# A change to a kernel

A Trainium2 kernel in Tile. Each change is traced through the code before it is run; then its result is given, and at the end why.

## The inputs

From the reference program:

~~~python
D_MODEL = 1024
BATCH = 1
SEQ = 2048
DEPTH = 1
DEC_BATCH = 1
DEC_SEQ = 32
PAST_LEN = 256
CHUNK = 64
Q_BLOCK = 128
MIX_WIDTH = D_MODEL
A_WIDTH = MIX_WIDTH // 2
B_WIDTH = MIX_WIDTH - A_WIDTH
A_HEADS = 4
A_DK = A_WIDTH // A_HEADS
A_DV = A_WIDTH // A_HEADS
B_HEADS = 8
B_DH = B_WIDTH // B_HEADS
D_FF = 4 * D_MODEL
EPS = 1e-6
SPLITS = [A_WIDTH, 2 * A_WIDTH, 3 * A_WIDTH, 4 * A_WIDTH,
          4 * A_WIDTH + B_WIDTH, 4 * A_WIDTH + 2 * B_WIDTH, 4 * A_WIDTH + 3 * B_WIDTH]
IN_COLS = 4 * A_WIDTH + 3 * B_WIDTH + B_HEADS
kernel_name = 'hymba_hgrn2_fox_streaming_step'
_drawn_inputs = setup_inputs
def setup_inputs(seed: int = 0) -> dict:
    key = jax.random.key(seed)
    ks = jax.random.split(key, 20)
    nrm = jax.random.normal
    f32 = jnp.float32
    return {
        'x_prompt': nrm(ks[0], (BATCH, SEQ, D_MODEL), f32),
        'x_sample': nrm(ks[1], (DEC_BATCH, DEC_SEQ, D_MODEL), f32),
        'cache_fox_k': nrm(ks[2], (DEPTH, DEC_BATCH, PAST_LEN, B_HEADS, B_DH), f32),
        'cache_fox_v': nrm(ks[3], (DEPTH, DEC_BATCH, PAST_LEN, B_HEADS, B_DH), f32),
        'cache_fox_logf': jax.nn.log_sigmoid(2.0 + nrm(ks[4], (DEPTH, DEC_BATCH, PAST_LEN, B_HEADS), f32)),
        'state_hgrn': 0.5 * nrm(ks[5], (DEPTH, DEC_BATCH, A_HEADS, A_DK, A_DV), f32),
        'norm1': 1.0 + 0.05 * nrm(ks[6], (DEPTH, D_MODEL), f32),
        'w_in': nrm(ks[7], (DEPTH, D_MODEL, IN_COLS), f32) * D_MODEL ** -0.5,
        'b_fox_f': 2.0 + 0.1 * nrm(ks[8], (DEPTH, B_HEADS), f32),
        'q_norm_gain': 1.0 + 0.05 * nrm(ks[9], (DEPTH, B_DH), f32),
        'k_norm_gain': 1.0 + 0.05 * nrm(ks[10], (DEPTH, B_DH), f32),
        'hgrn_lb_logits': 0.1 * nrm(ks[11], (DEPTH + 1, A_WIDTH), f32),
        'hgrn_out_norm': 1.0 + 0.05 * nrm(ks[12], (DEPTH, A_WIDTH), f32),
        'w_out': nrm(ks[13], (DEPTH, MIX_WIDTH, D_MODEL), f32) * MIX_WIDTH ** -0.5,
        'norm2': 1.0 + 0.05 * nrm(ks[14], (DEPTH, D_MODEL), f32),
        'w_up': nrm(ks[15], (DEPTH, D_MODEL, D_FF), f32) * D_MODEL ** -0.5,
        'w_down': nrm(ks[16], (DEPTH, D_FF, D_MODEL), f32) * D_FF ** -0.5,
    }
def setup_inputs(seed=0):
    import zlib
    import numpy as np
    out = dict(_drawn_inputs(seed))
    spreads = {}
    factors = {'cache_fox_logf': 2.709, 'q_norm_gain': 4.83, 'hgrn_out_norm': 2.832}
    for name, (base, spread) in spreads.items():
        noise = np.random.default_rng([zlib.crc32(name.encode()), seed]).standard_normal(out[name].shape)
        drawn = base * np.exp(spread * noise) if base else spread * noise
        out[name] = __import__('jax').numpy.asarray(drawn.astype(out[name].dtype))
    for name, factor in factors.items():
        out[name] = (out[name] * factor).astype(out[name].dtype)
    return out
~~~

## The kernel

This version passes the check below. Parts that the changes do not touch are left out, as marked.

~~~python
import heapq
from contextlib import ExitStack
import concourse.bass as bass
import concourse.tile as tile
from concourse import mybir
from concourse.masks import make_identity
from concourse._compat import with_exitstack
F32 = mybir.dt.float32
F32R = mybir.dt.float32r
BF16 = mybir.dt.bfloat16
U32 = mybir.dt.uint32
AF = mybir.ActivationFunctionType
ALU = mybir.AluOpType
AX = mybir.AxisListType
PSUM = bass.MemoryType.PSUM
DRAM = bass.MemoryType.DRAM
P = 128
D = 1024
KT = D // P
T = 2048
TS = 32
PAST = 256
NK = PAST + TS
HB = 8
DH = 64
HA = 4
CH = 64
FF = 4096
EPS = 1e-6
NEG = -1.0e30
SQ = 2
QN = [544 if q == SQ else 512 for q in range(4)]
QCH = [[(0, 272), (272, 272)] if q == SQ else [(0, 512)] for q in range(4)]
QT = [[(0, 128), (128, 128), (256, 128), (384, 128)] + ([(512, 32)] if q == SQ else []) for q in range(4)]
class Flow:
    def __init__(self):
        self.t = 0.0
        self.n = 0
        self.q = []
    def spawn(self, gen, lat=0.0):
        self.n += 1
        heapq.heappush(self.q, (self.t + lat, self.n, gen))
    def step(self):
        due, n, gen = heapq.heappop(self.q)
        self.t = max(self.t, due)
        lat = next(gen, None)
        if lat is not None:
            heapq.heappush(self.q, (self.t + lat, n, gen))
    def pump(self):
        while self.q and self.q[0][0] <= self.t:
            self.step()
    def until(self, cond):
        while not cond():
            self.step()
    def dense(self, *gens):
        for g in gens:
            for _ in g:
                self.pump()
# ... lines 59 to 66 left out
):
# ... lines 68 to 70 left out
    KLAT, QLAT, HLAT, SL = 9.0, 8.0, 7.0, 4.5
    BLAT, TLAT, MLAT = 7.5, 1.2, 4.0
    PACE = [2.0, 2.0, 2.6, 3.5]
    AT = 9
    def mm(out, lhsT, rhs, start, stop):
        n = rhs.free_size()
        if rhs.dtype == F32:
            flow.t += max(n, 32) * 4 * 0.00042
        else:
            flow.t += n * 0.00042 if n >= 256 else 0.213
        pe.matmul(out, lhsT, rhs, start=start, stop=stop)
    def tp(out, in_, idn):
        flow.t += 0.109
        pe.transpose(out, in_, idn)
# ... lines 85 to 93 left out
    dram = ctx.enter_context(tc.tile_pool(name="dram", bufs=1, space=DRAM))
    const = ctx.enter_context(tc.tile_pool(name="const", bufs=1))
    acts = ctx.enter_context(tc.tile_pool(name="acts", bufs=2))
    wpool = ctx.enter_context(tc.tile_pool(name="wpool", bufs=2))
    rows = ctx.enter_context(tc.tile_pool(name="rows", bufs=2))
    small = ctx.enter_context(tc.tile_pool(name="small", bufs=4))
    att = ctx.enter_context(tc.tile_pool(name="att", bufs=2))
    ps_x = ctx.enter_context(tc.tile_pool(name="ps_x", bufs=3, space=PSUM))
    ps_o = ctx.enter_context(tc.tile_pool(name="ps_o", bufs=1, space=PSUM))
    ps_stack = ExitStack()
    ps_mm = ps_stack.enter_context(tc.tile_pool(name="ps_mm", bufs=2, space=PSUM))
    ps_tr = ps_stack.enter_context(tc.tile_pool(name="ps_tr", bufs=2, space=PSUM))
    KS = dram.tile([HB, P, T], F32, name="KS")
    QS = dram.tile([HB, P, T], F32, name="QS")
    VS = dram.tile([T, HB, P], F32, name="VS")
    NC = dram.tile([HB, 2, T], F32, name="NC")
    MTH = dram.tile([D, T + TS], F32, name="MTH")
    MTL = dram.tile([D, T + TS], F32, name="MTL")
    X2 = dram.tile([544, D], F32, name="X2")
    KSS = dram.tile([TS, HB * DH], F32, name="KSS")
    QSS = dram.tile([HB * DH, TS], F32, name="QSS")
    VSS = dram.tile([TS, HB * DH], F32, name="VSS")
    NCS = dram.tile([HB, NK], F32, name="NCS")
    act.preload_act_table_set("natural_log_exp_and_others")
    identr = const.tile([P, P], F32R, name="identr")
    ident = identr.bitcast(F32)
    id0 = rows.tile([P, P], F32, tag="id0", name="id0", bufs=1)
    make_identity(nc, id0)
    dve.tensor_copy(identr, id0)
    phalf = const.tile([P, 8], F32, name="phalf")
    pool.memset(phalf, -0.5)
    def rstd(out, ss, n, cnt):
        pool.tensor_scalar(out, ss, 1.0 / cnt, EPS, op0=ALU.mult, op1=ALU.add)
        pool.tensor_tensor(out, out, phalf[0:out.shape[0], 0:n], op=ALU.pow)
    def load_w(src, kt, ncols, pfx):
        raw = wpool.tile([P, kt, ncols], F32, tag="wraw", name=f"wr{pfx}", bufs=2)
        sp.dma_start(raw, src.rearrange("(k p) c -> p k c", p=P))
        hi = wpool.tile([P, kt, ncols], F32R, tag="whi", name=f"wh{pfx}")
        act.copy(hi, raw)
        lo = wpool.tile([P, kt, ncols], F32R, tag="wlo", name=f"wl{pfx}")
        pool.tensor_tensor(lo, raw, hi.bitcast(F32), op=ALU.subtract)
        return hi, lo
    def mm3(out, wh, wl, ah, al, kts):
        n = len(kts)
        for i, (kw, ka) in enumerate(kts):
            if i:
                yield
            mm(out, wh(kw), ah(ka), start=(i == 0), stop=False)
            mm(out, wh(kw), al(ka), start=False, stop=False)
            mm(out, wl(kw), ah(ka), start=False, stop=(i == n - 1))
    uid = [0]
    def nid():
        uid[0] += 1
        return uid[0]
    def new_acts(q):
        n = QN[q]
        u = nid()
        hi = acts.tile([P, KT, n], F32R, tag="ahi", name=f"ahi{u}")
        lo = acts.tile([P, KT, n], F32R, tag="alo", name=f"alo{u}")
        return hi, lo
    def to_acts(row, w, hi, lo, t0):
        for g in range(row.shape[1] // 512):
            tr = ps_tr.tile([P, 4, P], F32, tag="tr", name=f"ta{nid()}")
            for j in range(4):
                kt = 4 * g + j
                tp(tr[:, j, 0:w], row[0:w, kt * P:(kt + 1) * P], ident[0:w, 0:w])
            act.copy(hi[:, 4 * g:4 * g + 4, t0:t0 + w], tr[:, :, 0:w])
            dve.tensor_tensor(lo[:, 4 * g:4 * g + 4, t0:t0 + w], tr[:, :, 0:w],
                              hi.bitcast(F32)[:, 4 * g:4 * g + 4, t0:t0 + w], op=ALU.subtract)
            yield TLAT
    def tok_rows(pr, sm, q, t0, w):
        if t0 < 512:
            return pr[q * 512 + t0:q * 512 + t0 + w, :]
        return sm[0:w, :]
    def load_gain(src):
        gb = const.tile([P, D], F32, tag="gbc", name=f"gbc{nid()}")
        sp.dma_start(gb, src.partition_broadcast(P))
        return gb
    row_use = []
    gains = []
    def build(q, done, gb, getrow, src=None, first=False):
# ... lines 175 to 178 left out
        if first:
            src = acts.tile([P, 4, D], F32, tag="ahi", name="stage")
# ... lines 181 to 185 left out
        def prep(t0, w):
            if src is not None and t0 < 512:
                x = src[:, t0 // P, :]
                row = x if first else rows.tile([P, D], F32, tag="row", name=f"row{nid()}")
            else:
                row = rows.tile([P, D], F32, tag="row", name=f"row{nid()}")
                x = row
                sp.dma_start(row[0:w, :], getrow(q, t0, w))
            ss = small.tile([P, 2], F32, tag="ss", name=f"ss{nid()}")
            for g in range(2):
                junk = rows.tile([P, 512], BF16, tag="junk", name=f"junk{nid()}", bufs=1)
                act.activation(junk[0:w, :], x[0:w, 512 * g:512 * g + 512], AF.Square,
                               accum_out=ss[0:w, g:g + 1])
            r = small.tile([P, 1], F32, tag="rs", name=f"rs{nid()}")
# ... lines 200 to 215 left out
    def load_mix(q, M):
        hi, lo = new_acts(q)
        for g in range(4):
            for dst, src in ((hi, MTH), (lo, MTL)):
                d = dst.bitcast(F32)[:, 2 * g:2 * g + 2, :]
                m = src[256 * g:256 * g + 256, :].rearrange("(k p) t -> p k t", p=P)
                sp.dma_start(d[:, :, 0:512], m[:, :, q * 512:(q + 1) * 512])
                if q == SQ:
                    sp.dma_start(d[:, :, 512:544], m[:, :, T:T + TS])
                yield MLAT
        M[q] = (hi, lo)
    def inv_norm(ss, cnt):
        t = tt([P, 544])[:, 0:ss.free_size()]
        act.activation(t, ss, AF.Ln, scale=1.0 / cnt, bias=epsc)
        act.activation(t, t, AF.Exp, scale=-0.5)
        return t
    def squares(x):
        n = x.free_size()
        sq = tt([P, 544])[:, 0:n]
        pool.tensor_tensor(sq, x, x, op=ALU.mult)
        sh = tt([P, 544], F32R)[:, 0:n]
        act.copy(sh, sq)
        sl = tt([P, 544], F32R)[:, 0:n]
        pool.tensor_tensor(sl, sq, sh.bitcast(F32), op=ALU.subtract)
        return sh, sl
    tmp_stack = ExitStack()
    tmp = tmp_stack.enter_context(tc.tile_pool(name="tmp", bufs=12))
    def tt(shape, dt=F32, tag="t", bufs=None):
        return tmp.tile(shape, dt, tag=tag, name=f"{tag}{nid()}", bufs=bufs)
    def strip(col, A, qs, evac):
        hi, lo = load_w(w_in[:, col:col + P], KT, P, nid())
        for q in qs:
            ah, al = A[q]
            for c0, n in QCH[q]:
                ps = ps_mm.tile([P, 512], F32, tag="mm", name=f"mm{nid()}")
# ... lines 251 to 259 left out
    def fox_gate(A, qs):
        wf = tmp.tile([P, KT, HB], F32, tag="wf", name=f"wf{nid()}", bufs=1)
        sp.dma_start(wf, w_in[:, 3584:3592].rearrange("(k p) c -> p k c", p=P))
        w2 = tmp.tile([P, KT, 40], F32R, tag="w2", name=f"w2{nid()}", bufs=1)
        dve.tensor_scalar(w2, ones[:, 0:40].unsqueeze(1).to_broadcast([P, KT, 40]), 0.0, None, op0=ALU.mult)
        dve.tensor_copy(w2[:, :, 0:8], wf)
        dve.tensor_tensor(w2[:, :, 32:40], wf, w2.bitcast(F32)[:, :, 0:8], op=ALU.subtract)
        for q in qs:
            ah, al = A[q]
            z = tt([HB, 544])
            for c0, n in QCH[q]:
                ps = ps_mm.tile([P, 512], F32, tag="mm", name=f"mm{nid()}")
# ... lines 272 to 278 left out
    def gate_tail(q, z):
            nt = len(QT[q])
            tr = ps_tr.tile([P, 8, HB], F32, tag="tr", name=f"tg{nid()}")
            for i, (t0, w) in enumerate(QT[q]):
                tp(tr[0:w, i, :], z[:, t0:t0 + w], ident[0:HB, 0:HB])
            X = small.tile([P, 5, HB], F32, tag="lx", name=f"lx{nid()}", bufs=1)
            Y = small.tile([P, 5, HB], F32, tag="ly", name=f"ly{nid()}", bufs=1)
            U = small.tile([P, 5, HB], F32, tag="lu", name=f"lu{nid()}", bufs=1)
            E = small.tile([P, 5, HB], F32, tag="le", name=f"le{nid()}", bufs=1)
            parts = [(P, 0, 4)] + ([(TS, 4, 1)] if nt == 5 else [])
            for w, a, m in parts:
# ... lines 290 to 297 left out
                ez = small.tile([P, 5, HB], F32, tag="lz", name=f"lz{nid()}", bufs=1)[s]
# ... lines 299 to 304 left out
                dve.tensor_scalar(x_, x_, 0.0, None, op0=ALU.min)
                dve.tensor_tensor(x_, x_, e_, op=ALU.subtract)
            sp.dma_start(nlp[q * 512:(q + 1) * 512, :].rearrange("(t p) h -> p t h", p=P), X[:, 0:4, :])
            yield 6.0
            lt = ps_tr.tile([HB, 512], F32, tag="tr", name=f"tl{nid()}")
# ... lines 310 to 317 left out
            cprev[0] = small.tile([HB, 1], F32, tag="cl", name=f"cl{nid()}", bufs=2)
# ... lines 319 to 322 left out
            dve.scalar_tensor_tensor(out=cl[:, 0:512], in0=c[:, 0:512], scalar=-1.0,
                                     in1=ch.bitcast(F32)[:, 0:512], op0=ALU.mult, op1=ALU.subtract)
            sp.dma_start(NC[:, 0, q * 512:(q + 1) * 512], ch.bitcast(F32)[:, 0:512])
            sp.dma_start(NC[:, 1, q * 512:(q + 1) * 512], cl.bitcast(F32)[:, 0:512])
            if nt == 5:
                sp.dma_start(nls, X[0:TS, 4, :])
                cg = small.tile([P, 2, HB], F32, tag="cg", name="cg", bufs=1)
                sp.dma_start(cg, cache_logf[0, 0].rearrange("(t p) h -> p t h", p=P))
                st = ps_tr.tile([HB, 512], F32, tag="tr", name=f"tl{nid()}")
# ... lines 332 to 343 left out
    def fox_k(A, qs, s):
        bufs = {}
        def evac(q, c0, n, ps):
            if c0 == 0:
                bufs[q] = tt([P, 544])
            act.copy(bufs[q][:, c0:c0 + n], ps[:, 0:n])
            if c0 + n == QN[q]:
                return finish(q, bufs[q])
        def norm(q, tr, w, m):
            g = 2 * m
            sq = tt([P, 544])[0:w, 0:m * P]
            act.activation(sq, tr, AF.Square)
            kn = tt([P, 544])[0:w, 0:m * P]
            act.copy(kn, tr)
            ss = small.tile([P, 8], F32, tag="kss", name=f"kss{nid()}")[0:w, 0:g]
            dve.tensor_reduce(out=ss, in_=sq.rearrange("p (g d) -> p g d", d=DH), axis=AX.X, op=ALU.add)
            r = small.tile([P, 8], F32, tag="krs", name=f"krs{nid()}")[0:w, 0:g]
# ... lines 361 to 365 left out
        def finish(q, z):
            tr = ps_tr.tile([P, 512], F32, tag="tr", name=f"tk{nid()}")
# ... lines 368 to 373 left out
            tb = ps_tr.tile([P, 512], F32, tag="tr", name=f"tk{nid()}")
# ... lines 375 to 378 left out
            lo = tt([P, 544], F32R)
            dve.tensor_tensor(lo[:, 0:512], tb, hi.bitcast(F32)[:, 0:512], op=ALU.subtract)
            store_pair(KS, q, s, lo, hi)
            fox_done[q] += 1
            if QN[q] > 512:
                yield 1.0
                tr = ps_tr.tile([P, 512], F32, tag="tr", name=f"tk{nid()}")
# ... lines 386 to 391 left out
    def store_pair(S, q, s, first, second):
        cols = slice(q * 512, (q + 1) * 512)
        for e in range(2):
            h = 2 * s + e
            sp.dma_start(S[h, 0:64, cols], first.bitcast(F32)[64 * e:64 * e + 64, 0:512])
            sp.dma_start(S[h, 64:128, cols], second.bitcast(F32)[64 * e:64 * e + 64, 0:512])
    def fox_q(A, qs, s):
        bufs = {}
        def evac(q, c0, n, ps):
            if c0 == 0:
                bufs[q] = tt([P, 544])
            act.copy(bufs[q][:, c0:c0 + n], ps[:, 0:n])
            if c0 + n == QN[q]:
                return finish(q, bufs[q])
        def norm(z, sh, sl):
            n = z.free_size()
            ss = ps_tr.tile([P, 512], F32, tag="tr", name=f"tq{nid()}")
            mm(ss[:, 0:n], two, sh, start=True, stop=False)
            mm(ss[:, 0:n], two, sl, start=False, stop=True)
            r = inv_norm(ss[:, 0:n], DH)
            dve.scalar_tensor_tensor(out=z, in0=z, scalar=qg, in1=r, op0=ALU.mult, op1=ALU.mult)
        def finish(q, z):
# ... lines 414 to 419 left out
            lo = tt([P, 544], F32R)
            dve.tensor_tensor(lo[:, 0:512], z[:, 0:512], hi.bitcast(F32)[:, 0:512], op=ALU.subtract)
            store_pair(QS, q, s, hi, lo)
            fox_done[q] += 1
# ... lines 424 to 428 left out
    def fox_v(A, qs, s):
        bufs = {}
        def evac(q, c0, n, ps):
            if c0 == 0:
                bufs[q] = tt([P, 544])
            act.copy(bufs[q][:, c0:c0 + n], ps[:, 0:n])
            if c0 + n == QN[q]:
                return finish(q, bufs[q])
        def finish(q, z):
            tr = ps_tr.tile([P, 512], F32, tag="tr", name=f"tv{nid()}")
# ... lines 439 to 445 left out
            for e in range(2):
                hl = tt([P, 544], F32R)
                o4 = hl[:, 0:512].rearrange("p (t x d) -> p t x d", x=2, d=DH)
                dve.tensor_copy(o4[:, :, 0, :], v4[:, :, e, :])
                dve.tensor_tensor(o4[:, :, 1, :], v4[:, :, e, :], o4.bitcast(F32)[:, :, 0, :], op=ALU.subtract)
                sp.dma_start(VS[q * 512:(q + 1) * 512, 2 * s + e, :].rearrange("(t p) c -> p t c", p=P),
                             hl.bitcast(F32)[:, 0:512].rearrange("p (t c) -> p t c", c=P))
            fox_done[q] += 1
            yield 0.5
            if QN[q] > 512:
                tr = ps_tr.tile([P, 512], F32, tag="tr", name=f"tv{nid()}")
# ... lines 457 to 463 left out
    FOX_N = [25 if q == SQ else 13 for q in range(4)]
    def fox(A, qs):
        yield from fox_gate(A, qs)
        for s in range(4):
            yield from fox_k(A, qs, s)
            yield from fox_v(A, qs, s)
            yield from fox_q(A, qs, s)
# ... lines 471 to 476 left out
    MIX_N = [HA + HB + 1 if q == SQ else HA + HB for q in range(4)]
    def c3(a):
        return a.rearrange("p (c s) -> p c s", s=CH)
    def hgrn(A, qs, h):
        st = {q: {} for q in qs}
        if S_cur[h] is None:
            S_cur[h] = tmp.tile([P, P], F32, tag=f"S{h}", name=f"S{h}i", bufs=2)
            dve.memset(S_cur[h], 0.0)
        def evac_f(q, c0, n, ps):
# ... lines 486 to 502 left out
            cols = small.tile([P, 3, 9], F32, tag="hc", name=f"hc{nid()}", bufs=4)
            b3 = c3(b[:, 0:512])
            dve.tensor_copy(cols[:, 0, 0:8], b3[:, :, 32])
            dve.tensor_tensor(cols[:, 1, 0:8], b3[:, :, 63], b3[:, :, 32], op=ALU.subtract)
            dve.tensor_copy(cols[:, 2, 0:8], b3[:, :, 63])
            if n > 512:
                dve.tensor_copy(cols[:, 0, 8:9], b[:, 528:529])
                dve.tensor_tensor(cols[:, 1, 8:9], b[:, 543:544], b[:, 528:529], op=ALU.subtract)
                dve.tensor_copy(cols[:, 2, 8:9], b[:, 543:544])
            nco = 9 if n > 512 else 8
            t = e
            dve.tensor_tensor(c3(t[:, 0:512]), b3, cols[:, 0, 0:8].unsqueeze(2).to_broadcast([P, 8, CH]),
                              op=ALU.subtract)
            if n > 512:
                dve.tensor_scalar(t[:, 512:n], b[:, 512:n], cols[:, 0, 8:9], None, op0=ALU.subtract)
            ec = small.tile([P, 3, 9], F32, tag="he", name=f"he{nid()}", bufs=4)
            act.activation(ec[:, :, 0:nco], cols[:, :, 0:nco], AF.Exp)
# ... lines 520 to 525 left out
        def evac_q(q, c0, n, ps):
# ... lines 527 to 534 left out
            EL = ec[:, 2, 0:8].rearrange("p (i two) -> p i two", two=2)
            cc = small.tile([P, 4, 8], F32, tag="hcc", name=f"hcc{nid()}", bufs=4)
# ... lines 537 to 546 left out
            QE = tt([P, 544])
            dve.tensor_tensor(c3(QE[:, 0:512]), c3(qr[:, 0:512]),
                              cc[:, 0, :].unsqueeze(2).to_broadcast([P, 8, CH]), op=ALU.mult)
            QX = tt([P, 4, CH], tag="qx", bufs=2)
# ... lines 551 to 556 left out
        def q_tail(q, d, qr, kr, QE, QX, K2, ec, dec):
# ... lines 558 to 562 left out
            ap = ps_x.tile([P, 4, P], F32, tag="x", name=f"xa{nid()}")
# ... lines 564 to 572 left out
            kp = ps_tr.tile([P, 4, P], F32, tag="tr", name=f"th{nid()}")
# ... lines 574 to 577 left out
            if n > 512:
                yield 0.5
                qt, ktl = qr[:, 512:544], kr[:, 512:544]
                ap = ps_x.tile([P, 512], F32, tag="x", name=f"xa{nid()}")
# ... lines 582 to 587 left out
                kp = ps_tr.tile([P, 512], F32, tag="tr", name=f"th{nid()}")
# ... lines 589 to 593 left out
        def evac_i(q, c0, n, ps):
            d = st[q]
            if c0 == 0:
                d["z"] = tt([P, 544])
            z = d["z"]
            act.copy(z[:, c0:c0 + n], ps[:, 0:n])
            if c0 + n < QN[q]:
                return None
            return i_tail(q, d, z)
        def i_tail(q, d, z):
            vp = ps_tr.tile([P, 4, P], F32, tag="tr", name=f"th{nid()}")
# ... lines 605 to 613 left out
            up = ps_x.tile([P, 4, P], F32, tag="x", name=f"xu{nid()}")
# ... lines 615 to 619 left out
            op = ps_x.tile([P, 4, P], F32, tag="x", name=f"xo{nid()}")
            QE, at, dec = d["QE"], d["at"], d["dec"]
            for i in range(4):
                mm(op[:, i, :], S_cur[h], QE[:, i * P:(i + 1) * P], start=True, stop=False)
                mm(op[:, i, :], v[:, i, :], at[:, i, :], start=False, stop=True)
                sn = tmp.tile([P, P], F32, tag=f"S{h}", name=f"S{h}_{nid()}", bufs=2)
# ... lines 626 to 635 left out
            if QN[q] > 512:
                yield 0.5
                ec = d["ec"]
                vp = ps_tr.tile([P, 512], F32, tag="tr", name=f"th{nid()}")
# ... lines 640 to 645 left out
                xp_ = ps_x.tile([P, 512], F32, tag="x", name=f"xu{nid()}")
# ... lines 647 to 658 left out
            for c0, w in ((0, 512), (512, TS))[0:1 + (n > 512)]:
                c = slice(c0, c0 + w)
                ss = ps_tr.tile([P, 512], F32, tag="tr", name=f"th{nid()}")
# ... lines 662 to 683 left out
        def g_tail(q, d, g):
# ... lines 685 to 692 left out
            ml = tt([P, 544], F32R)[:, 0:n]
            dve.tensor_tensor(ml, o, mh.bitcast(F32), op=ALU.subtract)
            for dst, src in ((MTH, mh), (MTL, ml)):
                sp.dma_start(dst[h * P:(h + 1) * P, q * 512:(q + 1) * 512], src.bitcast(F32)[:, 0:512])
# ... lines 697 to 700 left out
        def scan():
            yield from strip(512 + h * P, A, qs, evac_f)
            yield from strip(h * P, A, qs, evac_q)
            yield from strip(1024 + h * P, A, qs, evac_i)
        return scan(), strip(1536 + h * P, A, qs, evac_g)
    cnt = {"kb0": 0, "kb1": 0, "qc": 0}
    def att_load_q(h, qb):
        qA = att.tile([P, 512], F32R, tag="qA", name=f"qA{nid()}")
        sp.dma_start(qA.bitcast(F32), QS[h, :, qb * 512:(qb + 1) * 512])
        i = cnt["qc"] % 2
        cnt["qc"] += 1
        qC = qCs[i]
        sp.dma_start(qC.bitcast(F32)[0:64, :], QS[h, 0:64, qb * 512:(qb + 1) * 512])
        return qA, qC, mpads[i]
    def att_load_kb(h, kb, w):
        kB = kBs[2 * w + cnt[f"kb{w}"] % 2]
        cnt[f"kb{w}"] += 1
        sp.dma_start(kB.bitcast(F32)[0:64, :], KS[h, 64:128, kb * 512:(kb + 1) * 512])
        sp.dma_start(kB.bitcast(F32)[64:66, :], NC[h, :, kb * 512:(kb + 1) * 512])
        return kB
    def att_max(h, qb, qC, mpad):
        mc = small.tile([P, 4, 4], F32, tag="mc", name=f"mc{nid()}", bufs=2)
        for kb in range(qb + 1):
            kB = att_load_kb(h, kb, 0)
            for j in range(4):
                n = 512 if kb < qb else max(256, P * (j + 1))
                mx = ps_x.tile([P, 512], F32, tag="x", name=f"mx{nid()}")
                mm(mx[:, 0:n], qC[0:96, j * P:(j + 1) * P], kB[0:96, 0:n], start=True, stop=True)
                if kb == qb:
                    dve.tensor_tensor(mx[:, j * P:n], mx[:, j * P:n], wq[:, 0:n - j * P], op=ALU.add)
                dve.tensor_reduce(out=mc[:, j, kb:kb + 1], in_=mx[:, 0:n], axis=AX.X, op=ALU.max)
                yield
        nm = small.tile([P, 4], F32, tag="nm", name=f"nm{nid()}", bufs=2)
        dve.tensor_reduce(out=nm, in_=mc[:, :, 0:qb + 1], axis=AX.X, op=ALU.max, negate=True)
        dve.tensor_copy(mpad[:, :, 0], nm)
        dve.tensor_tensor(mpad[:, :, 1], nm, mpad.bitcast(F32)[:, :, 0], op=ALU.subtract)
        yield
        yield
        mt = ps_tr.tile([P, 4, P], F32R, tag="tr", name=f"mt{nid()}")
# ... lines 740 to 743 left out
    def att_main(h, qb, qA, qC):
        ot = ps_o.tile([P, 512], F32, tag="ot", name=f"ot{nid()}")
        acc = att.tile([P, 512], F32, tag="acc", name=f"acc{nid()}")
        last = 4 * qb + 3
        pvs = []
        for kb in range(qb + 1):
            kB = att_load_kb(h, kb, 1)
            kA = att.tile([P, 512], F32R, tag="kA", name=f"kA{nid()}")
            sp.dma_start(kA.bitcast(F32), KS[h, :, kb * 512:(kb + 1) * 512])
            V = att.tile([P, 4, P], F32R, tag="V", name=f"V{nid()}")
# ... lines 754 to 756 left out
            for i in range(4):
# ... lines 758 to 760 left out
                st = ps_x.tile([P, 512], F32, tag="x", name=f"st{nid()}")
# ... lines 762 to 769 left out
                ph = att.tile([P, 512], F32R, tag="ph", name=f"ph{nid()}", bufs=LAG + 1)
                act.copy(ph[:, off:], st[:, off:])
                pl = att.tile([P, 512], F32R, tag="pl", name=f"pl{nid()}", bufs=LAG + 1)
                dve.tensor_tensor(pl[:, off:], st[:, off:], ph.bitcast(F32)[:, off:], op=ALU.subtract)
                if kt == 0:
                    dve.tensor_copy(acc, st)
                else:
                    dve.tensor_tensor(acc[:, off:], acc[:, off:], st[:, off:], op=ALU.add)
                def pv(V=V, i=i, ph=ph, pl=pl, off=off, kt=kt):
                    mm(ot[:, off:], V[:, i, :], ph[:, off:], start=(kt == 0), stop=False)
                    mm(ot[:, off:], V[:, i, :], pl[:, off:], start=False, stop=(kt == last))
                pvs.append(pv)
                yield pace[0]
        for pv in pvs:
            pv()
            yield pace[0] / 2
        flow.spawn(att_end(h, qb, ot, acc), 0.0)
    def att_end(h, qb, ot, acc):
        r_ = slice(64 * (h % 2), 64 * (h % 2) + 64)
        ah = att.tile([P, 512], F32R, tag="ph", name=f"ach{nid()}", bufs=LAG + 1)
        act.copy(ah, acc)
        al = att.tile([P, 512], F32R, tag="pl", name=f"acl{nid()}", bufs=LAG + 1)
        dve.tensor_tensor(al, acc, ah.bitcast(F32), op=ALU.subtract)
        os = att.tile([P, 512], F32, tag="os", name=f"os{nid()}", bufs=1)
        act.copy(os[r_, :], ot[0:64, :])
        dve.tensor_tensor(os[r_, :], os[r_, :], ot[64:128, :], op=ALU.add)
        yield 2.0
        rs = ps_x.tile([P, 512], F32, tag="x", name=f"rs{nid()}")
        mm(rs, sel[:, h % 2, :], ah, start=True, stop=False)
        mm(rs, sel[:, h % 2, :], al, start=False, stop=True)
        act.activation(acc[r_, :], rs[r_, :], AF.Ln)
        act.activation(acc[r_, :], acc[r_, :], AF.Exp, scale=-1.0)
        dve.tensor_tensor(os[r_, :], os[r_, :], acc[r_, :], op=ALU.mult)
        mh = att.tile([P, 512], F32R, tag="ph", name=f"mh{nid()}", bufs=LAG + 1)
        act.copy(mh[r_, :], os[r_, :])
        ml = att.tile([P, 512], F32R, tag="pl", name=f"ml{nid()}", bufs=LAG + 1)
        dve.tensor_tensor(ml[r_, :], os[r_, :], mh.bitcast(F32)[r_, :], op=ALU.subtract)
        cols = slice(qb * 512, (qb + 1) * 512)
        f = slice(512 + h * DH, 512 + (h + 1) * DH)
        sp.dma_start(MTH[f, cols], mh.bitcast(F32)[r_, :])
        sp.dma_start(MTL[f, cols], ml.bitcast(F32)[r_, :])
        mix_done[qb] += 1
        att_done[qb] += 1
    LAG = 2
    pace = [0.0]
    def attention(units, each):
        h, qb = units[0]
        qA, qC, mpad = att_load_q(h, qb)
        yield 3.0
        for _ in att_max(h, qb, qC, mpad):
            yield 0.6
        for i, (h, qb) in enumerate(units):
            pace[0] = each[qb]
            nx = None
            if i + 1 < len(units):
                h1, qb1 = units[i + 1]
                n = att_load_q(h1, qb1)
                nx = att_max(h1, qb1, n[1], n[2])
                steps, have = 4 * (qb1 + 1) + 4, 0
            m, tot = 0, 4 * (qb + 1)
            for lat in att_main(h, qb, qA, qC):
                m += 1
                yield lat / 2
                while nx is not None and have < steps * m // (tot + 1):
                    have += 1
                    if next(nx, -1) is None:
                        yield 0.3
                yield lat / 2
            if nx is not None:
                for _ in nx:
                    yield 0.6
                qA, qC, mpad = n
    sample_done = []
    def sample_attention():
        ck = cache_k[0, 0].rearrange("(t p) h d -> p t (h d)", p=P)
        cv = cache_v[0, 0].rearrange("(t p) h d -> p t (h d)", p=P)
        for hp in range(4):
            c = slice(hp * P, (hp + 1) * P)
            kc = tt([P, 2, P], tag="kc", bufs=1)
            sp.dma_start(kc, ck[:, :, c])
            vc = tt([P, 2, P], tag="vc", bufs=1)
            sp.dma_start(vc, cv[:, :, c])
            kv = tt([TS, 2, P], tag="kv", bufs=1)
            for i, src in enumerate((KSS, VSS)):
                sp.dma_start(kv[:, i, :], src[:, c])
            om = tt([TS, P], tag="om", bufs=1)
            for e in range(2):
                h = 2 * hp + e
                hc = slice(e * DH, (e + 1) * DH)
                kT = tt([65, 320], tag="kT", bufs=1)
                sp.dma_start(kT[64:65, 0:NK], NCS[h:h + 1, :])
                dve.memset(kT[64:65, NK:320], 1.0)
                sp.dma_start(kT[0:DH, NK:320], QSS[h * DH:(h + 1) * DH, :])
                yield 3.0
                tr = ps_tr.tile([P, 512], F32, tag="tr", name=f"ts{nid()}")
                for t in range(2):
                    tp(tr[0:DH, t * P:(t + 1) * P], kc[:, t, hc], ident)
                tp(tr[0:DH, 256:288], kv[:, 0, hc], ident[0:TS, 0:TS])
                act.copy(kT[0:DH, 0:NK], tr[0:DH, 0:NK])
                yield 1.0
                sps = ps_x.tile([P, 512], F32, tag="x", name=f"sx{nid()}")
                mm(sps[0:TS, 0:NK], kT[:, NK:320], kT[:, 0:NK], start=True, stop=True)
                dve.tensor_tensor(sps[0:TS, PAST:NK], sps[0:TS, PAST:NK], wq[0:TS, 0:TS], op=ALU.add)
                nm = small.tile([P, 1], F32, tag="snm", name=f"snm{nid()}")
                dve.tensor_reduce(out=nm[0:TS], in_=sps[0:TS, 0:NK], axis=AX.X, op=ALU.max, negate=True)
                p = tt([TS, NK], tag="sp", bufs=1)
                l = small.tile([P, 1], F32, tag="sl", name=f"sl{nid()}")
                act.activation(p, sps[0:TS, 0:NK], AF.Exp, bias=nm[0:TS], accum_out=l[0:TS])
                dve.reciprocal(l[0:TS], l[0:TS])
                yield 3.0
                pt = ps_tr.tile([P, 512], F32, tag="tr", name=f"ts{nid()}")
                for t in range(2):
                    tp(pt[:, t * TS:(t + 1) * TS], p[:, t * P:(t + 1) * P], ident[0:TS, 0:TS])
                tp(pt[0:TS, 64:96], p[:, PAST:NK], ident[0:TS, 0:TS])
                pT = tt([P, 96], tag="pT", bufs=1)
                act.copy(pT[:, 0:64], pt[:, 0:64])
                act.copy(pT[0:TS, 64:96], pt[0:TS, 64:96])
                yield 1.2
                ov = ps_x.tile([P, 512], F32, tag="x", name=f"so{nid()}")
                mm(ov[0:TS, 0:DH], pT[:, 0:TS], vc[:, 0, hc], start=True, stop=False)
                mm(ov[0:TS, 0:DH], pT[:, TS:2 * TS], vc[:, 1, hc], start=False, stop=False)
                mm(ov[0:TS, 0:DH], pT[0:TS, 64:96], kv[:, 1, hc], start=False, stop=True)
                dve.tensor_scalar(om[:, hc], ov[0:TS, 0:DH], l[0:TS], None, op0=ALU.mult)
            yield 0.5
            tr = ps_tr.tile([P, 512], F32, tag="tr", name=f"ts{nid()}")
            tp(tr[:, 0:TS], om, ident[0:TS, 0:TS])
            mh = tt([P, TS], F32R, tag="smh", bufs=1)
            act.copy(mh, tr[:, 0:TS])
            ml = tt([P, TS], F32R, tag="sml", bufs=1)
            dve.tensor_tensor(ml, tr[:, 0:TS], mh.bitcast(F32), op=ALU.subtract)
            f = slice(512 + hp * P, 512 + (hp + 1) * P)
            sp.dma_start(MTH[f, T:T + TS], mh.bitcast(F32))
            sp.dma_start(MTL[f, T:T + TS], ml.bitcast(F32))
        mix_done[SQ] += 1
        sample_done.append(1)
    out_done = [0] * 4
    y_done = [0] * 4
    def acc_tile(ffp):
        return ffp.tile([P, 4352], F32, tag="acc", name=f"acc{nid()}")
    def by_tokens(a):
        return a[:, 0:4 * D].rearrange("p (t c) -> p t c", c=D)
    def load_x(q, X, ffp):
        X[q] = by_tokens(acc_tile(ffp))
        for hf in range(2):
            for t in range(4):
                c = slice(512 * hf, 512 * hf + 512)
                sp.dma_start(X[q][:, t, c], xp[q * 512 + t * P:q * 512 + (t + 1) * P, c])
                yield MLAT
    def add_tokens(acc, ah, al, w, evac=None):
        for hf in range(2):
            c = slice(512 * hf, 512 * hf + 512)
            hi, lo = load_w(w[:, c], 2, 512, nid())
            for t in range(4):
                ts = slice(t * P, (t + 1) * P)
                ps = ps_mm.tile([P, 512], F32, tag="mm", name=f"mm{nid()}")
                yield from mm3(ps, lambda k: ah(k)[:, ts], lambda k: al(k)[:, ts],
                               lambda k: hi[:, k, :], lambda k: lo[:, k, :], [(0, 0), (1, 1)])
                dve.tensor_tensor(acc[:, t, c], acc[:, t, c], ps, op=ALU.add)
                if evac is not None:
                    flow.spawn(evac(t, c), 1.5)
                yield
    def out_proj(q, M, X, ffp):
        mh, ml = M[q]
        if q != SQ:
            for g in range(KT // 2):
                yield from add_tokens(X[q], lambda k: mh[:, 2 * g + k, :], lambda k: ml[:, 2 * g + k, :],
                                      w_out[256 * g:256 * g + 256, :])
            out_done[q] = KT
            return
        for s in range(KT):
            cs = slice(s * P, (s + 1) * P)
            hi, lo = load_w(w_out[:, cs], KT, P, nid())
            ob = ffp.tile([P, 544], F32, tag="r", name=f"ob{nid()}", bufs=1)
            xt = ffp.tile([TS, P], F32, tag="xs", name=f"xs{nid()}", bufs=2)
            sp.dma_start(xt, xs[:, cs])
            for c0, n in QCH[q]:
                ps = ps_mm.tile([P, 512], F32, tag="mm", name=f"mm{nid()}")
                yield from mm3(ps[:, 0:n], lambda k: hi[:, k, :], lambda k: lo[:, k, :],
                               lambda k: mh[:, k, c0:c0 + n], lambda k: ml[:, k, c0:c0 + n],
                               [(k, k) for k in range(KT)])
                act.copy(ob[:, c0:c0 + n], ps[:, 0:n])
                yield
            flow.spawn(out_tail(q, cs, X[q], xt, ob), 0.8)
    def out_tail(q, cs, x2, xt, ob):
        tr = ps_tr.tile([P, 4, P], F32, tag="tr", name=f"tx{nid()}")
        for i in range(4):
            tp(tr[:, i, :], ob[:, i * P:(i + 1) * P], ident)
        dve.tensor_tensor(x2[:, :, cs], x2[:, :, cs], tr, op=ALU.add)
        sp.dma_start(X2[0:512, cs].rearrange("(t p) c -> p t c", p=P), x2[:, :, cs])
        tr = ps_tr.tile([P, 4, P], F32, tag="tr", name=f"tx{nid()}")
        tp(tr[0:TS, 0, :], ob[:, 512:544], ident)
        dve.tensor_tensor(xt, xt, tr[0:TS, 0, :], op=ALU.add)
        sp.dma_start(X2[512:544, cs], xt)
        out_done[q] += 1
        yield 0.1
    GS = 2
    NG = FF // (GS * P)
    def ffn(q, H, X, ffp, inner=None, at=None):
        hh, hl = H[q]
        yac = []
        def up(f, us):
            hi, lo = load_w(w_up[:, f * P:(f + 1) * P], KT, P, nid())
            uh = ffp.tile([P, 544], F32R, tag="uh", name=f"uh{nid()}", bufs=GS + 1)
            ul = ffp.tile([P, 544], F32R, tag="ul", name=f"ul{nid()}", bufs=GS + 1)
            for c0, n in QCH[q]:
                ps = ps_mm.tile([P, 512], F32, tag="mm", name=f"mm{nid()}")
                yield from mm3(ps[:, 0:n], lambda k: hi[:, k, :], lambda k: lo[:, k, :],
                               lambda k: hh[:, k, c0:c0 + n], lambda k: hl[:, k, c0:c0 + n],
                               [(k, k) for k in range(KT)])
                r = ffp.tile([P, 544], F32, tag="r", name=f"r{nid()}", bufs=1)
                act.activation(r[:, 0:n], ps[:, 0:n], AF.Relu)
                dve.tensor_tensor(r[:, 0:n], r[:, 0:n], r[:, 0:n], op=ALU.mult)
                act.copy(uh[:, c0:c0 + n], r[:, 0:n])
                dve.tensor_tensor(ul[:, c0:c0 + n], r[:, 0:n], uh.bitcast(F32)[:, c0:c0 + n], op=ALU.subtract)
                yield
            us.append((uh, ul))
        def store(t, c):
            r0 = q * 512 + t * P
            sp.dma_start(yp[r0:r0 + P, c], X[q][:, t, c])
            y_done[q] += 1
            yield 0.1
        def down(g, us):
            w = w_down[g * GS * P:(g + 1) * GS * P, :]
            if q != SQ:
                yield from add_tokens(X[q], lambda k: us[k][0], lambda k: us[k][1], w,
                                      store if g == NG - 1 else None)
                return
            if g == 0:
                yac.append(acc_tile(ffp).rearrange("p (d n) -> p d n", n=544))
            for hf in range(2):
                hi, lo = load_w(w[:, 512 * hf:512 * hf + 512], GS, 512, nid())
                for e in range(4):
                    ws = slice(e * P, (e + 1) * P)
                    for c0, n in QCH[q]:
                        ps = ps_mm.tile([P, 512], F32, tag="mm", name=f"mm{nid()}")
                        yield from mm3(ps[:, 0:n], lambda k: hi[:, k, ws], lambda k: lo[:, k, ws],
                                       lambda k: us[k][0][:, c0:c0 + n], lambda k: us[k][1][:, c0:c0 + n],
                                       [(k, k) for k in range(GS)])
                        ya = yac[0][:, 4 * hf + e, c0:c0 + n]
                        if g == 0:
                            dve.tensor_copy(ya, ps[:, 0:n])
                        else:
                            dve.tensor_tensor(ya, ya, ps[:, 0:n], op=ALU.add)
                        yield
        prev = None
        for g in range(NG):
            us = []
            for f in range(GS):
                yield from up(g * GS + f, us)
                if f == 0 and prev is not None:
                    yield from down(g - 1, prev)
            prev = us
            if g == at:
                yield from inner()
        yield from down(NG - 1, prev)
        if q == SQ:
            flow.spawn(y_tail(q, yac[0], ffp), 2.0)
    def y_tail(q, yac, ffp):
        for dt in range(KT):
            cs = slice(dt * P, (dt + 1) * P)
            xt = rows.tile([P, D], F32, tag="row", name=f"xy{nid()}")[:, 0:640].rearrange("p (t c) -> p t c", c=P)
            sp.dma_start(xt[:, 0:4, :], X2[0:512, cs].rearrange("(t p) c -> p t c", p=P))
            sp.dma_start(xt[0:TS, 4, :], X2[512:544, cs])
            yield 5.0
            tr = ps_tr.tile([P, 4, P], F32, tag="tr", name=f"ty{nid()}")
            for j in range(4):
                tp(tr[:, j, :], yac[:, dt, j * P:(j + 1) * P], ident)
            dve.tensor_tensor(xt[:, 0:4, :], xt[:, 0:4, :], tr, op=ALU.add)
            sp.dma_start(yp[q * 512:(q + 1) * 512, cs].rearrange("(t p) c -> p t c", p=P), xt[:, 0:4, :])
            tr = ps_tr.tile([P, 4, P], F32, tag="tr", name=f"ty{nid()}")
            tp(tr[0:TS, 0, :], yac[:, dt, 512:544], ident)
            dve.tensor_tensor(xt[0:TS, 4, :], xt[0:TS, 4, :], tr[0:TS, 0, :], op=ALU.add)
            sp.dma_start(ys[:, cs], xt[0:TS, 4, :])
            yield 5.0
    A, M, H = {}, {}, {}
    def xrow(q, t0, w):
        return tok_rows(xp, xs, q, t0, w)
    def x2row(q, t0, w):
        return X2[t0:t0 + w, :]
    def after(cond, make):
        while not cond():
            yield 0.5
        yield from make()
    def start(cond, make):
        flow.spawn(after(cond, make))
    def heads(qs, hs, late=False):
        gates = []
        for h in hs:
            scan, g = hgrn(A, qs, h)
            yield from scan
            if not late:
                yield from g
            else:
                gates.append(g)
        for g in gates:
            yield from g
    flow.spawn(build(0, A, None, xrow, None, True))
    flow.until(lambda: 0 in A)
    zero = tt([P, 544])[:, 0:512]
    dve.memset(zero, 0.0)
    wq = const.tile([P, 256], F32, name="wq")
    pool.affine_select(out=wq, in_=zero[:, 0:256], compare_op=ALU.is_ge, fill=NEG, base=0,
                       pattern=[[-1, 256]], channel_multiplier=1)
    wk = const.tile([P, 256], F32, name="wk")
    pool.affine_select(out=wk, in_=zero[:, 0:256], compare_op=ALU.is_ge, fill=NEG, base=-128,
                       pattern=[[1, 256]], channel_multiplier=-1)
    ones = tmp.tile([P, P], F32, name="ones", tag="ones", bufs=1)
    dve.memset(ones, 1.0)
    tri = tmp.tile([P, P], F32, name="tri", tag="tri", bufs=1)
    pool.affine_select(out=tri, in_=ones, compare_op=ALU.is_ge, fill=0.0, base=0,
                       pattern=[[1, P]], channel_multiplier=-1)
    sel = const.tile([P, 2, P], F32R, name="sel")
    dve.tensor_copy(sel, zero[:, 0:256].rearrange("p (e m) -> p e m", e=2))
    for e in range(2):
        dve.tensor_copy(sel[:, e, 64 * e:64 * e + 64], ones[:, 0:64])
    kg = tmp.tile([P, DH], F32, name="kg", tag="kg", bufs=1)
    sp.dma_start(kg, k_gain[0].partition_broadcast(P))
    qg = const.tile([P, 1], F32, name="qg")
    for e in range(2):
        sp.dma_start(qg[64 * e:64 * e + 64, :], q_gain[0].rearrange("(p o) -> p o", o=1))
    dve.tensor_scalar(qg, qg, float(DH) ** -0.5, None, op0=ALU.mult)
    epsc = const.tile([P, 1], F32, name="epsc")
    dve.memset(epsc, EPS)
    oner = tmp.tile([P, P], F32R, name="oner", tag="oner", bufs=1)
    dve.tensor_copy(oner, ones)
    two = tmp.tile([P, P], F32R, name="two", tag="two", bufs=1)
    for e in range(2):
        dve.tensor_copy(two[64 * e:64 * e + 64, :], sel.bitcast(F32)[64 * e:64 * e + 64, e, :])
    bfox = const.tile([P, HB], F32, name="bfox")
    sp.dma_start(bfox, b_fox_f[0].partition_broadcast(P))
    og = const.tile([P, HA], F32, name="og")
    sp.dma_start(og, out_norm[0].rearrange("(h p) -> p h", p=P))
    lbl = const.tile([P, 2, HA], F32, name="lbl")
    sp.dma_start(lbl, lb_logits.rearrange("r (h p) -> p r h", p=P))
    lmx = const.tile([P, HA], F32, name="lmx")
    dve.tensor_tensor(lmx, lbl[:, 0, :], lbl[:, 1, :], op=ALU.max)
    lex = const.tile([P, 2, HA], F32, name="lex")
    for r in range(2):
        dve.tensor_tensor(lex[:, r, :], lbl[:, r, :], lmx, op=ALU.subtract)
    act.activation(lex, lex, AF.Exp)
    dve.tensor_tensor(lmx, lex[:, 0, :], lex[:, 1, :], op=ALU.add)
    dve.reciprocal(lmx, lmx)
    lb = const.tile([P, HA], F32, name="lb")
    dve.tensor_tensor(lb, lex[:, 0, :], lmx, op=ALU.mult)
    oml = const.tile([P, HA], F32, name="oml")
    dve.tensor_scalar(oml, lb, -1.0, 1.0, op0=ALU.mult, op1=ALU.add)
    kBs = []
    for i in range(4):
        t = const.tile([98, 512], F32R, name=f"kB{i}")
        dve.tensor_copy(t[64:98, :], zero[64:98, :])
        dve.tensor_copy(t[96:98, :].rearrange("p (a b) -> p a b", b=P),
                        ones[96:98, :].unsqueeze(1).to_broadcast([2, 4, P]))
        kBs.append(t)
    qCs = []
    for i in range(2):
        t = const.tile([98, 512], F32R, name=f"qC{i}")
        dve.tensor_copy(t[64:98, :], zero[64:98, :])
        dve.tensor_copy(t[64:66, :].rearrange("p (a b) -> p a b", b=P),
                        ones[64:66, :].unsqueeze(1).to_broadcast([2, 4, P]))
        qCs.append(t)
    mpads = []
    for i in range(2):
        mpads.append(const.tile([P, 4, 2], F32R, name=f"mpad{i}"))
    smask = tmp.tile([P, 544], F32, tag="smask", name="smask", bufs=1)
    dve.memset(smask, 1.0)
    dve.memset(smask[:, 0:512].rearrange("p (c s) -> p c s", s=CH)[:, :, 0], 0.0)
    dve.memset(smask[:, 512:513], 0.0)
    ATs = []
    for i in range(2):
        t = tmp.tile([P, 4, P], F32, tag=f"AT{i}", name=f"AT{i}", bufs=1)
        dve.memset(t, 0.0)
        ATs.append(t)
    gb1 = gains[0]
    flow.spawn(build(1, A, gb1, xrow))
    flow.dense(fox(A, (0,)))
    flow.until(lambda: 1 in A)
    flow.dense(fox(A, (1,)))
    start(lambda: fox_done[0] == FOX_N[0] and fox_done[1] == FOX_N[1],
          lambda: attention([(h, qb) for qb in (0, 1) for h in range(HB)], PACE))
    flow.dense(heads((0, 1), (0, 1)), heads((0,), (2, 3)))
    flow.spawn(build(2, A, gb1, xrow))
    flow.dense(heads((1,), (2, 3)))
    flow.until(lambda: 2 in A)
    flow.spawn(build(3, A, gb1, xrow))
    flow.dense(fox(A, (2,)))
    flow.until(lambda: 3 in A)
    flow.dense(fox(A, (3,)))
    start(lambda: fox_done[2] == FOX_N[2] and fox_done[3] == FOX_N[3] and att_done[1] == HB,
          lambda: attention([(h, qb) for qb in (2, 3) for h in range(HB)], PACE))
    start(lambda: fox_done[SQ] == FOX_N[SQ], sample_attention)
    flow.dense(heads((2, 3), (0, 1)), heads((2,), (2, 3)))
    start(lambda: mix_done[0] == MIX_N[0], lambda: load_mix(0, M))
    flow.dense(heads((3,), (2, 3), True))
    flow.until(lambda: all(g == HA for g in hg_done) and sample_done)
    tmp_stack.close()
    ps_stack.close()
    ps_mm = ctx.enter_context(tc.tile_pool(name="ps_mm2", bufs=3, space=PSUM))
    ps_tr = ctx.enter_context(tc.tile_pool(name="ps_tr2", bufs=1, space=PSUM))
    ffp = ctx.enter_context(tc.tile_pool(name="ffp", bufs=2))
    gb2 = load_gain(norm2[0])
    X = {}
    def mix(q):
        start(lambda: mix_done[q] == MIX_N[q], lambda: load_mix(q, M))
    def out_then_norm(q):
        flow.until(lambda: q in M)
        yield from out_proj(q, M, X, ffp)
        start(lambda: out_done[q] == KT, lambda: build(q, H, gb2, x2row, X[q]))
    for _ in load_x(0, X, ffp):
        pass
    flow.spawn(load_x(1, X, ffp))
    mix(1)
    flow.dense(out_then_norm(0))
    flow.dense(out_then_norm(1))
    flow.until(lambda: 0 in H)
    flow.dense(ffn(0, H, X, ffp))
    flow.until(lambda: 1 in H and y_done[0] == 8)
    mix(2)
    flow.spawn(load_x(2, X, ffp), 20.0)
    flow.dense(ffn(1, H, X, ffp, lambda: out_then_norm(2), AT))
    flow.until(lambda: 2 in H and y_done[1] == 8)
    mix(3)
    flow.spawn(load_x(3, X, ffp), 20.0)
    flow.dense(ffn(2, H, X, ffp, lambda: out_then_norm(3), AT))
    flow.until(lambda: 3 in H)
    flow.dense(ffn(3, H, X, ffp))
    flow.until(lambda: not flow.q)
_INS = ['x_prompt', 'x_sample', 'cache_fox_k', 'cache_fox_v', 'cache_fox_logf', 'state_hgrn',
        'norm1', 'w_in', 'b_fox_f', 'q_norm_gain', 'k_norm_gain', 'hgrn_lb_logits', 'hgrn_out_norm',
        'w_out', 'norm2', 'w_up', 'w_down']
_OUTS = [((1, 2048, 1024), 'float32'), ((1, 32, 1024), 'float32'),
# ... lines 1200 to 1203 left out
def kernel(**inputs):
# ... lines 1205 to 1211 left out
    for name in _INS:
        a = _np.ascontiguousarray(inputs[name])
        arrays[f"in_{name}_dram"] = a
        args.append(nc.dram_tensor(f"in_{name}_dram", a.shape, _mybir.dt.from_np(a.dtype), kind="ExternalInput").ap())
    for i, (shape, dtype) in enumerate(_OUTS):
        dt = _mybir.dt.from_np(_np.dtype(dtype))
        args.append(nc.dram_tensor(f"out_{i}_dram", shape, dt, kind="ExternalOutput").ap())
# ... lines 1219 to 1223 left out
~~~

## The check

Each version is built for the chip and then run in the instruction-level simulator with its race detector on. The run must end, and the outputs must be finite and agree with the reference within bounds. A version can fail by a data race, a semaphore race, a deadlock, NaN or inf, wrong values, a read of memory that it has not written, or a refusal by the build. The simulator fills memory that was never written with NaN and refuses most reads of bytes that still belong to an earlier tile. Tile gives a tile its slot at its first write; tiles of one tag take their slots in the order in which the code first writes them, while other ready work may be reordered; a deadlock over slots is found when the kernel is built.

## Change 1, to the kernel above

~~~diff
--- before.py
+++ after.py
@@ -976,11 +976,12 @@
                 yield from mm3(ps[:, 0:n], lambda k: hi[:, k, :], lambda k: lo[:, k, :],
                                lambda k: hh[:, k, c0:c0 + n], lambda k: hl[:, k, c0:c0 + n],
                                [(k, k) for k in range(KT)])
-                r = ffp.tile([P, 544], F32, tag="r", name=f"r{nid()}", bufs=1)
-                act.activation(r[:, 0:n], ps[:, 0:n], AF.Relu)
-                dve.tensor_tensor(r[:, 0:n], r[:, 0:n], r[:, 0:n], op=ALU.mult)
-                act.copy(uh[:, c0:c0 + n], r[:, 0:n])
-                dve.tensor_tensor(ul[:, c0:c0 + n], r[:, 0:n], uh.bitcast(F32)[:, c0:c0 + n], op=ALU.subtract)
+                z = ps[:, 0:n]
+                r = ffp.tile([P, 544], F32, tag="r", name=f"r{nid()}", bufs=1)[:, 0:n]
+                act.activation(r, z, AF.Relu)
+                dve.tensor_tensor(z, z, r, op=ALU.mult)
+                act.activation(uh[:, c0:c0 + n], r, AF.Square)
+                dve.tensor_tensor(ul[:, c0:c0 + n], z, uh.bitcast(F32)[:, c0:c0 + n], op=ALU.subtract)
                 yield
             us.append((uh, ul))
         def store(t, c):
~~~

### Trace

1. The diff has one hunk, inside `up` in `ffn`.
 - `z = ps[:, 0:n]` names the PSUM tile just accumulated (pool `ps_mm2`, tag "mm", 3 banks).
 - `r` keeps tag "r" in `ffp`, bufs=1, [P, 544] F32, and is now sliced at creation to n columns.
 - Relu reads `z` and writes `r`, as before.
 - The DVE product is `z*r`, written into PSUM over `z`; it was `r*r` in SBUF.
 - `uh` comes from ACT `Square(r)` instead of a copy of the squared `r`.
 - `ul` is `z - uh`, with `z` read from PSUM.

2. Values. For a positive pre-activation a = 1.5: `r` = 1.5, `z` becomes 2.25, `uh` = Square(1.5) stored as F32R, and `ul` = 2.25 - `uh`. For a = -2: `r` = 0, `z` = -0.0, `uh` = 0 and `ul` is a zero. Does a different rounding on ScalarE break the split? No: `ul` is taken against the stored `uh` through `uh.bitcast(F32)`, so `uh + ul` recovers the DVE product up to the rounding of `ul`, and an error of Square lands in `ul`. No infinity arises from either finite factor.

3. Is each operand legal? The product reads `z` (PSUM) and `r` (SBUF) and writes PSUM. The Trainium skill's PSUM page lets a VectorE instruction take at most one tensor input from PSUM and requires 4-byte write dtypes; there is one PSUM input and the output is F32. The subtraction reads `z` from PSUM and `uh` from SBUF, again one PSUM input, and its output is in SBUF. Shapes are [128, n] throughout, n = 512, or 272 twice for q = 2, where `uh[:, 272:544]` matches. `Square` writes F32R directly from an activation; the output conversion is the same one that a copy into F32R needs, and the following matmuls read `uh` as F32R. That closes as legal.

4. Does Square hit a missing table? `act.preload_act_table_set("natural_log_exp_and_others")` is issued early, and `prep` already runs `AF.Square` on the same engine. The back end places a load before an activation that needs one, as the Trainium skill's ScalarE page states. A switch would cost time only.

5. Order over the bank. The sequence is: the last matmul of `mm3` writes `ps`; ACT Relu reads it; DVE reads and overwrites it; DVE reads it for `ul`. Could the DVE write overtake the Relu read, or meet it in the same bank? The DVE product reads `r`, which Relu writes, so it depends on Relu's completion by true data, and the tracked write-after-read on `z` says the same. The Square then touches only `r` and `uh`, both in SBUF, so it may run beside the DVE product without sharing a bank. `ul` must follow both the product, a same-engine read after write in PSUM, and Square. The pipeline drain alone would not secure the first, but the access is to a pool tile and Tile tracks that dependency. No unordered pair remains.

6. In-place output: `z` is both in0 and out with an identical access pattern, so each element is read at the address where it is later written, and a PSUM operand excludes the two-port mode that shifts halves. It closes.

7. Written bits. The DVE write neither sets nor clears them. Does a later group accumulate on the squared value? The next holder of the bank starts with `mm3`'s `start=(i == 0)`, which clears the bits and overwrites. No further matmul goes into this `ps` after i = 7. Closed.

8. Slots. `ps` was free after Relu; now it is held until `ul` is written, hence until `uh` and `ul` have slots. With GS = 2 both have 3 slots. f = 0, 1, 2 take fresh ones. f = 3 (g = 1, second) needs slot 0, held by the pair of g = 0 until `down(0)`. The loop emits `down(g - 1, prev)` after f = 0 of the group, so `down(0)` comes between f = 2 and f = 3, and its `ps` tiles precede f = 3's. For f = 4 the slot is that of f = 1, also freed by `down(0)`. At the end, f = 31 needs f = 28's slot, freed by `down(14)`, which is emitted just before it. Every wait points backward in code order.

9. Slot of `r`: bufs=1, last readers now the product and Square. The next Relu waits for both. `ob` of `out_proj` shares the tag; for q = 2 it runs within `inner` at g = 9, between complete `up` calls, and its `out_tail` is spawned and reads only `ob`, `xt` and its own "tr" tiles, needing no later `r`. No cycle forms. For q = 2, the second chunk's `r` writes 272 columns and exactly those are read, so no unwritten byte is read.

10. Names: `z` is local to `up`; the lambdas passed to `mm3` use `hi`, `lo`, `hh`, `hl`, `c0` and `n`, and are consumed before `z` is rebound. The spawned generators do not capture it.

11. Weighing: no fault was met. The riskiest new access is the DVE write over `z` in a PSUM bank that ACT has just read; the read of `r` in `dve.tensor_tensor(z, z, r, op=ALU.mult)` closes it. The forecast is a pass, with a small remainder for the F32R output of Square.

Verdict before the run: it passes the check (chance of passing: 94 in 100).

### Result

The version passed the check. It also gave the right result on a Trainium2 chip.

## Why change 1 passed

A near version was refused by the build:

~~~text
AssertionError: scalar_tensor_tensor: in0 and in1 cannot both be in PSUM; an instruction reads at most one non-scalar input from PSUM (copy one to SBUF first)
  line 1183, in hymba_step: flow.dense(ffn(0, H, X, ffp))
  line 57, in dense: for _ in g:
  line 1017, in ffn: yield from up(g * GS + f, us)
  line 980, in up: dve.scalar_tensor_tensor(out=z, in0=z, scalar=0.0, in1=z, op0=ALU.max, op1=ALU.mult)
~~~

From that version to this one:

~~~diff
--- before.py
+++ after.py
@@ -978,6 +978,8 @@
                                [(k, k) for k in range(KT)])
                 z = ps[:, 0:n]
-                dve.scalar_tensor_tensor(out=z, in0=z, scalar=0.0, in1=z, op0=ALU.max, op1=ALU.mult)
-                act.copy(uh[:, c0:c0 + n], z)
+                r = ffp.tile([P, 544], F32, tag="r", name=f"r{nid()}", bufs=1)[:, 0:n]
+                act.activation(r, z, AF.Relu)
+                dve.tensor_tensor(z, z, r, op=ALU.mult)
+                act.activation(uh[:, c0:c0 + n], r, AF.Square)
                 dve.tensor_tensor(ul[:, c0:c0 + n], z, uh.bitcast(F32)[:, c0:c0 + n], op=ALU.subtract)
                 yield
~~~

The place most likely to break is the product over the matmul's PSUM bank. `dve.tensor_tensor(z, z, r, op=ALU.mult)` has one PSUM input, `z`; its other input, `r`, is an SBUF tile from `ffp`. The later subtraction also has one PSUM input, because `uh` is in SBUF.

The near version used `in0=z` and `in1=z` in one instruction. The build refused it with "in0 and in1 cannot both be in PSUM". The lines that differ put the Relu result in `r`, so one factor comes from SBUF. The deciding rule is in the message. The Trainium skill's PSUM page agrees on the limit, but says that the chip reads the second such input as zeros without reporting an error; here the build stops it first.

Order holds too. The product needs `r`, which `act.activation(r, z, AF.Relu)` writes after reading `z`, so DVE cannot overwrite the bank under that read. `act.activation(uh[:, c0:c0 + n], r, AF.Square)` stays in SBUF and shares no bank with the product. Values hold because `ul` is `z` minus the stored `uh`, so a rounding difference between the Square and the DVE product goes into `ul`. The product is written as 4-byte F32, as PSUM requires. The version passed the simulator check and gave the right result on the chip.

The trace in hindsight. Step 3 decided it: one PSUM input in each DVE instruction, which is the rule the near version broke. Step 5 closed the overwrite of the bank through the dependency on `r`.

Step 9 is false where it says that `out_tail` "reads only `ob`, `xt` and its own "tr" tiles": it also reads and writes `x2`, in `dve.tensor_tensor(x2[:, :, cs], x2[:, :, cs], tr, op=ALU.add)`. That access needs no later `r`, so the conclusion stands. The slot counts in step 8 recount correctly.

Step 3 accepted the F32R output of `Square` by likeness to a copy, without a stated rule. The build and both runs settle that doubt.

To carry over. When an elementwise VectorE step is moved to work on a PSUM tile in place, count its PSUM tensor inputs, keeping the other in SBUF, and check that the overwrite depends on any other engine's read of that bank.
